# A change to a kernel

A Trainium2 kernel in Tile. Each change is traced through the code before it is run; then its result is given, and at the end why.

## The inputs

From the reference program:

~~~python
D_MODEL = 1024
BATCH = 1
SEQ = 1024
DEPTH = 1
DEC_BATCH = 8
DEC_SEQ = 16
PAST_LEN = 256
CHUNK = 64
D_MIX = D_MODEL
D_ATT = D_MIX // 2
HEAD_DIM = 64
N_HEADS = D_ATT // HEAD_DIM
D_CONV = D_MIX - D_ATT
CONV_WIDTH = 31
CONV_STATE = CONV_WIDTH - 1
D_FF = 2816
Q_BLOCK = 128
N_MOD = 9
EPS = 1e-6
D_IN = 3 * D_ATT + N_HEADS + 2 * D_CONV
kernel_name = "fox_conformer_hybrid_stream_step"
_first_inputs = setup_inputs
_narrow_inputs = setup_inputs
~~~

The reference program's inputs, by name, type and shape:

~~~text
x_prompt: float32 [1, 1024, 1024]
x_sample: float32 [8, 16, 1024]
c_prompt: float32 [1, 1024]
c_sample: float32 [8, 1024]
cache_k: float32 [1, 8, 256, 8, 64]
cache_v: float32 [1, 8, 256, 8, 64]
cache_logf: float32 [1, 8, 256, 8]
state_conv: float32 [1, 8, 30, 512]
w_ada: float32 [1, 1024, 9216]
b_ada: float32 [1, 9216]
g_ffn1: float32 [1, 1024]
w_up1: float32 [1, 1024, 5632]
w_down1: float32 [1, 2816, 1024]
g_mix: float32 [1, 1024]
w_in: float32 [1, 1024, 2568]
b_f: float32 [1, 8]
g_q: float32 [1, 64]
g_k: float32 [1, 64]
conv_w: float32 [1, 31, 512]
conv_b: float32 [1, 512]
conv_ln_g: float32 [1, 512]
conv_ln_b: float32 [1, 512]
w_out: float32 [1, 1024, 1024]
g_ffn2: float32 [1, 1024]
w_up2: float32 [1, 1024, 5632]
w_down2: float32 [1, 2816, 1024]
g_final: float32 [1, 1024]
~~~

## The kernel

This version passes the check below. Parts that the changes do not touch are left out, as marked.

~~~python
from contextlib import ExitStack
import concourse.bass as bass
import concourse.tile as tile
from concourse import mybir
from concourse._compat import with_exitstack
from concourse.masks import make_identity
F32 = mybir.dt.float32
F32R = mybir.dt.float32r
BF16 = mybir.dt.bfloat16
AF = mybir.ActivationFunctionType
ALU = mybir.AluOpType
AX = mybir.AxisListType
PSUM = bass.MemoryType.PSUM
DRAM = bass.MemoryType.DRAM
P = 128
D = 1024
KD = D // P
SEQ = 1024
NS = 8
TS = 16
NTOK = SEQ + NS * TS
C = 384
NC3 = NTOK // C
DFF = 2816
NF = DFF // P
H = 8
DH = 64
DA = H * DH
DC = 512
CW = 31
ST = CW - 1
PAST = 256
# ... lines 33 to 46 left out
):
    nc = tc.nc
    pe, act, dve, pool_e, sp = nc.tensor, nc.scalar, nc.vector, nc.gpsimd, nc.sync
    def open_pool(name, side, bufs=1, **kw):
        m = tc.tile_pool(name=name, bufs=bufs, side=side, reuse_waits="tile", **kw)
        return m, m.__enter__()
    def close_pool(m):
        m.__exit__(None, None, None)
    const = ctx.enter_context(tc.tile_pool(name="const", bufs=1, side="left"))
    xp = ctx.enter_context(tc.tile_pool(name="xp", bufs=1, side="left"))
    tp = ctx.enter_context(tc.tile_pool(name="tp", bufs=4, side="left"))
    dram = ctx.enter_context(tc.tile_pool(name="dram", bufs=1, space=DRAM))
    def tmp(n, name="tmp", p=P):
        t = tp.tile([P, 768], F32, tag="tmp", name=name)
# ... lines 61 to 70 stand in the diff
                t = self.pool.tile([P, WSL], F32, tag="raw", name="raw", bufs=3)
                v = t[:, :a * b].rearrange("p (a b) -> p a b", b=b)
                sp.dma_start(v, src)
                self.raw[self.nd] = t[:, :a * b]
                self.nd += 1
        def split(self, n):
            while self.ns < min(n, self.limit):
                self.dma(self.ns + 1)
                _, a, b = self.blocks[self.ns]
                raw = self.raw.pop(self.ns)
# ... lines 81 to 87 stand in the diff
                self.ns += 1
                self.dma(self.ns + 3)
        def take(self, i):
            self.split(i + 1)
            return self.hl.pop(i)
    def kpn(ap):
        return ap.rearrange("(k p) n -> p k n", p=P)
# ... lines 95 to 105 left out
        for kind, i in ffn_units():
# ... lines 107 to 116 left out
    for ct in range(4):
        for half in range(2):
# ... lines 119 to 125 left out
    for half in range(2):
        for n in range(4):
            blocks.append((kpn(w_out[half * 512:(half + 1) * 512, n * 256:(n + 1) * 256]), 4, 256))
    b_f2 = len(blocks)
    blocks += ffn_blocks(w_up2, w_down2)
    ws = Stream(blocks)
# ... lines 132 to 137 stand in the diff
    cw = const.tile([P, 4, CW], F32, name="cw")
    gqc = const.tile([P, 1], F32, name="gqc")
    gkb = const.tile([P, DH], F32, name="gkb")
    bfb = const.tile([P, H], F32, name="bfb")
    mods = const.tile([P, 72, 9], F32, name="mods")
    amod = const.tile([P, 3, KD, 9], F32, name="amod")
    hgate = const.tile([P, 2, KD, 9], F32, name="hgate")
    cst = const.tile([P, KD, 18], F32R, name="cst")
    xt = [xp.tile([P, KD, C], F32, name=f"x{c}") for c in range(NC3)]
    bada = vecs[:, 0:72]
    gnorm = [vecs[:, 72 + 8 * i:80 + 8 * i] for i in range(3)]
    convb, lng, lnb = (vecs[:, 96 + 4 * i:100 + 4 * i] for i in range(3))
    qd = dram.tile([NTOK, DA], F32, name="qd")
    kd = dram.tile([NTOK, DA], F32, name="kd")
# ... lines 152 to 160 stand in the diff
    ma, adp = open_pool("ada", "right")
# ... lines 162 to 183 stand in the diff
    pool_e.affine_select(out=maskd, in_=maskd, pattern=[[-1, P]], compare_op=ALU.is_ge, fill=NEG, base=0, channel_multiplier=1)
    def T(out, in_):
        pe.transpose(out, in_, ident[:in_.shape[0], :in_.shape[0]])
    act.activation(cwide, cwide, AF.Silu)
    pc = bank("pc")
    for k in range(KD):
# ... lines 190 to 206 stand in the diff
            for k in range(4):
                T(b[:, k * P:(k + 1) * P], t[:, (hf * 4 + k) * P:(hf * 4 + k + 1) * P])
            dst = xt[c][:, hf * 4:hf * 4 + 4, o * P:(o + 1) * P]
            src = b.rearrange("p (k t) -> p k t", t=P)
            if hf:
                act.copy(dst, src)
            else:
                dve.tensor_copy(dst, src)
    ADA_ORDER = [2, 0, 3, 1, 4, 5] + list(range(6, 18))
    def finish_mod(j):
        m, ks = j // 2, slice(4 * (j % 2), 4 * (j % 2) + 4)
        sl = mods[:, 4 * j:4 * j + 4, :]
        if m in (1, 4, 7):
            i = m // 3
            dve.scalar_tensor_tensor(
                amod[:, i, ks], sl, 1.0, gnorm[i][:, ks].unsqueeze(2).to_broadcast([P, 4, 9]), ALU.add, ALU.mult)
# ... lines 223 to 263 stand in the diff
                return False
# ... lines 265 to 271 stand in the diff
        for kk in range(1, 4):
            sq = tmp(768, "sq").rearrange("p (k t) -> p k t", t=C)
            act.activation(sq, x[:, 2 * kk:2 * kk + 2, :], AF.Square)
# ... lines 275 to 294 stand in the diff
                hi, lo = hh[c][:, kt, :n], hl[c][:, kt, :n]
                dve.scalar_tensor_tensor(t[:, k, :n], x[:, kt, :n], A[:, kt, 0:1], r[:, :n], ALU.mult, ALU.mult)
                act.activation(hi, t[:, k, :n], AF.Identity, bias=S[:, kt, 0:1])
                dve.scalar_tensor_tensor(lo, t[:, k, :n], S[:, kt, 0:1], r32(hi), ALU.add, ALU.subtract)
            if c == 2 and k2 % 2:
                ks = slice(2 * k2 - 2, 2 * k2 + 2)
                sh = [P, 4, NS, TS]
                t = tmp(512, "ts")
                t4 = t.rearrange("p (k s t) -> p k s t", k=4, t=TS)
                tk = t.rearrange("p (k t) -> p k t", k=4)
                dve.tensor_tensor(tk, x[:, ks, n:], r[:, n:].unsqueeze(1).to_broadcast([P, 4, P]), ALU.mult)
                dve.tensor_tensor(t4, t4, A[:, ks, 1:9].unsqueeze(3).to_broadcast(sh), ALU.mult)
# ... lines 307 to 315 stand in the diff
        pe.matmul(out, lhsT=wh, rhs=ml_, start=False, stop=False)
        pe.matmul(out, lhsT=wl, rhs=mh_, start=False, stop=last)
    def residual(c, dt, b, gate):
        xs = xt[c][:, dt, :]
        n = C if c < 2 else 256
        dve.scalar_tensor_tensor(xs[:, :n], b[:, :n], gate[:, dt, 0:1], xs[:, :n], ALU.mult, ALU.add)
        if c == 2:
            t = tmp(P, "rs")
            dve.tensor_tensor(
                t.rearrange("p (s t) -> p s t", t=TS), b[:, 256:C].rearrange("p (s t) -> p s t", t=TS),
                gate[:, dt, 1:9].unsqueeze(2).to_broadcast([P, NS, TS]), ALU.mult)
            dve.tensor_tensor(xs[:, 256:], xs[:, 256:], t, ALU.add)
    def glu_mm(c, w0, w1):
        pa, pb = bank("ua"), bank("ub")
# ... lines 330 to 342 stand in the diff
            dve.tensor_tensor(g32, pb[:, :C], sg, ALU.mult)
            cs = slice(c * C, (c + 1) * C)
# ... lines 345 to 405 stand in the diff
    usv = [t[:, ST + SEQ:].rearrange("p (s t) -> p s t", t=ST + TS) for t in u]
    mask_s = up_.tile([TS, H, TS], BF16, name="mask_s")
    sel = up_.tile([40, H, TS], F32, name="sel")
    pool_e.memset(mask_s, 0.0)
    pool_e.affine_select(out=mask_s, in_=mask_s, pattern=[[0, H], [1, TS]], compare_op=ALU.is_ge, fill=NEG, base=0, channel_multiplier=-1)
    pool_e.memset(sel, 0.0)
    pool_e.memset(sel[0:8], 1.0)
    pool_e.affine_select(out=sel[0:8], in_=sel[0:8], pattern=[[-1, H], [0, TS]], compare_op=ALU.is_equal, fill=0.0, base=0, channel_multiplier=1)
# ... lines 414 to 442 stand in the diff
    def glu(ct, c, w0, w1):
        pa, pb = glu_mm(c, w0, w1)
        sg = tmp(C, "sg")
# ... lines 446 to 448 left out
        if c == 2:
            dve.tensor_tensor(
                usv[ct][:, :, ST:], pa[:, 256:C].rearrange("p (s t) -> p s t", t=TS),
# ... lines 452 to 458 stand in the diff
        w = [ws.take(b_u + 2 * ct + i) for i in range(2)]
# ... lines 460 to 467 stand in the diff
        t = tmp(DC, "cst", ST)
# ... lines 469 to 484 stand in the diff
    def out_rows(flat, tt):
        return flat[0][tt * P:(tt + 1) * P] if tt < 8 else flat[1]
# ... lines 487 to 493 stand in the diff
        dve.reciprocal(z, z)
        dve.tensor_tensor(z, z, e, ALU.mult)
        dve.tensor_tensor(e, z, z, ALU.mult)
        dve.tensor_scalar(q, e, 1.0 / 17, 1.0 / 15, ALU.mult, ALU.add)
        for d in (13, 11, 9, 7, 5, 3, 1):
            dve.tensor_tensor(q, q, e, ALU.mult)
            dve.tensor_scalar(q, q, 1.0 / d, None, ALU.add)
        dve.scalar_tensor_tensor(q, z, 2.0, q, ALU.mult, ALU.mult)
# ... lines 502 to 507 stand in the diff
        for hf in range(2):
            b = bank("lfT")
            for i in range(4):
                T(b[:H, i * P:(i + 1) * P], lf[:, hf * 4 + i, :])
            t = tmp(512, "nf", H)
# ... lines 513 to 532 stand in the diff
                s = 2 * s2 + j
                dve.tensor_tensor_scan(tv[:, j, :PAST], one_row.to_broadcast([H, PAST]),
                                       b[:H, j * 256:(j + 1) * 256], 0.0, ALU.mult, ALU.subtract)
# ... lines 536 to 541 stand in the diff
        ws.split(i0 + 4)
        for tt in [8] + list(range(8)):
            c, o = divmod(tt, 3)
# ... lines 545 to 555 left out
            if cb < 2:
                act.copy(t, b[:, :256])
                if cb == 0:
                    dve.tensor_tensor(fl[:, tt, :], b[:, 256:264], bfb, ALU.add)
# ... lines 560 to 566 stand in the diff
                act.activation(rr, rr, AF.Sqrt, scale=1.0 / DH, bias=eps)
                dve.reciprocal(rr, rr)
                tv = t.rearrange("p (h d) -> p h d", h=4)
# ... lines 570 to 586 stand in the diff
    oth = op_.tile([P, 4, NTOK], F32R, name="oth")
    otl = op_.tile([P, 4, NTOK], F32R, name="otl")
    msp, sap = open_pool("sa", "left")
# ... lines 590 to 613 left out
    for src, dst in ((k8, kts), (q8, qts)):
# ... lines 615 to 651 left out
        st = sap.tile([P, 4], F32, tag="sst", name="sst", bufs=3)
# ... lines 653 to 679 left out
    def s_e(s):
        b = bank("sOT")
        T(b[:, :P], ovs[s])
        for j in range(2):
# ... lines 684 to 687 left out
            dve.tensor_sub(otl[rows, :, cols], src, r32(oth[rows, :, cols]))
    for n in range(NS + 4):
# ... lines 690 to 700 stand in the diff
    mat, ap_ = open_pool("at", "left")
    ld = {}
# ... lines 703 to 709 left out
    nfb, Qs, Kh, Vs = {}, {}, {}, {}
# ... lines 711 to 715 left out
        for hf in range(2):
# ... lines 717 to 724 left out
        Vs[h] = ap_.tile([P, 8, P], F32R, tag="Vs", name="Vs", bufs=2)
        cols = slice(j * DH, (j + 1) * DH)
        for hf in range(2):
# ... lines 728 to 759 left out
            st = ap_.tile([P, 4], F32, tag="st", name="st", bufs=6)
# ... lines 761 to 765 left out
    def st_b(h, j):
        t0, t1 = Tt.pop((h, 2 * j)), Tt.pop((h, 2 * j + 1))
        po = ps2.tile([P, 256], F32, tag="o", name="po", bufs=1)
        pend = None
        def pv(kt2, ph, pl):
            for kk in range(2):
# ... lines 772 to 778 stand in the diff
            for kk in range(2):
# ... lines 780 to 825 stand in the diff
            for ct in range(1, 4):
# ... lines 827 to 840 stand in the diff
                t = tmp(n, "lny")
                act.activation(t, acc[ct][:, a:a + n], AF.Silu, scale=lng[:, ct:ct + 1], bias=lnb[:, ct:ct + 1])
# ... lines 843 to 845 left out
            for a, n, t in parts:
                act.copy(th[:, a:a + n], t)
                dve.tensor_sub(tl[:, a:a + n], t, r32(th[:, a:a + n]))
# ... lines 849 to 873 stand in the diff
        for d2 in range(2):
            for c in range(NC3):
                b = bank("wo")
                cs = slice(c * C, (c + 1) * C)
                ds = slice(d2 * P, (d2 + 1) * P)
# ... lines 879 to 884 stand in the diff
    wo = [ws.take(b_out + 4 + n) for n in range(4)]
    for c in range(NC3):
        cs = slice(c * C, (c + 1) * C)
        for n in range(4):
            wh, wl = wo[n]
            for d2 in range(2):
                b = bank("wo")
                ds = slice(d2 * P, (d2 + 1) * P)
# ... lines 893 to 915 stand in the diff
            for hf in range(2):
# ... lines 917 to 924 stand in the diff
    close_pool(mps)
_INS = [
# ... lines 927 to 934 left out
def kernel(**inputs):
# ... lines 936 to 948 left out
    for i, shape in enumerate(_OUTS):
        args.append(nc.dram_tensor(f"out_{i}_dram", shape, F32, kind="ExternalOutput").ap())
# ... lines 951 to 954 left out
~~~

## The check

Each version is built for the chip and then run in the instruction-level simulator with its race detector on. The run must end, and the outputs must be finite and agree with the reference within bounds. A version can fail by a data race, a semaphore race, a deadlock, NaN or inf, wrong values, a read of memory that it has not written, or a refusal by the build. The simulator fills memory that was never written with NaN and refuses most reads of bytes that still belong to an earlier tile. Tile gives a tile its slot at its first write; tiles of one tag take their slots in the order in which the code first writes them, while other ready work may be reordered; a deadlock over slots is found when the kernel is built.

## Change 1, to the kernel above

~~~diff
--- before.py
+++ after.py
@@ -61,10 +61,25 @@
         return t[:p, :n]
     def r32(ap):
         return ap.bitcast(F32)
+    pending = []
+    def defer(n, f):
+        pending.append([n, f])
+    def tick():
+        for e in pending:
+            e[0] -= 1
+        due = [e for e in pending if e[0] <= 0]
+        for e in due:
+            pending.remove(e)
+        for _, f in due:
+            f()
+    def flush():
+        while pending:
+            tick()
     class Stream:
         def __init__(self, blocks):
             self.blocks, self.raw, self.hl = blocks, {}, {}
             self.nd = self.ns = 0
+            self.sub = dve
         def dma(self, n):
             while self.nd < min(n, self.limit):
                 src, a, b = self.blocks[self.nd]
@@ -81,7 +96,7 @@
                 hi = self.pool.tile([P, WSL], F32R, tag="wh", name="wh", bufs=4)
                 lo = self.pool.tile([P, WSL], F32R, tag="wl", name="wl", bufs=4)
                 act.copy(hi[:, :a * b], raw)
-                dve.tensor_sub(lo[:, :a * b], raw, r32(hi[:, :a * b]))
+                self.sub.tensor_sub(lo[:, :a * b], raw, r32(hi[:, :a * b]))
                 self.hl[self.ns] = tuple(
                     t[:, :a * b].rearrange("p (a b) -> p a b", b=b) for t in (hi, lo)
                 )
@@ -132,6 +147,7 @@
     ident = const.tile([P, P], F32, name="ident")
     identb = const.tile([P, P], BF16, name="identb")
     ones = const.tile([P, P], F32, name="ones")
+    onesr = const.tile([P, P], F32R, name="onesr")
     maskd = const.tile([P, P], BF16, name="maskd")
     eps = const.tile([P, 1], F32, name="eps")
     vecs = const.tile([P, 108], F32, name="vecs")
@@ -152,9 +168,12 @@
     vd = dram.tile([NTOK, DA], F32, name="vd")
     nfd = dram.tile([H, SEQ], F32, name="nfd")
     nfsd = dram.tile([H, NS, LK], F32, name="nfsd")
-    mps, ps = open_pool("ps", "left", bufs=8, space=PSUM)
+    mps, ps = open_pool("ps", "left", space=PSUM)
+    nb = 8
     def bank(name="b"):
-        return ps.tile([P, 512], F32, tag="b", name=name)
+        return ps.tile([P, 512], F32, tag="b", name=name, bufs=nb)
+    man = tc.manual_schedule(engines={mybir.EngineType.PE})
+    man.__enter__()
     mw, wp = open_pool("w1", "left")
     ws.pool, ws.limit = wp, b_out
     mh, hp = open_pool("h1", "left")
@@ -162,22 +181,31 @@
     mpro, pro = open_pool("pro", "right")
     xrows = [x_prompt[0, i * P:(i + 1) * P, :] for i in range(8)] + [x_sample.rearrange("s t d -> (s t) d")]
     cwide = pro.tile([9, D], F32, tag="cw", name="cwide")
-    vrow = pro.tile([108, P], F32, tag="vrow", name="vrow")
-    cwrow = pro.tile([CW, DC], F32, tag="cwrow", name="cwrow")
+    vrow = pro.tile([80, P], F32, tag="vrow", name="vrow")
+    vrow2 = adp.tile([28, P], F32, tag="vrow2", name="vrow2")
+    cst32 = pro.tile([P, KD, 9], F32, tag="cst32", name="cst32")
+    xin = {}
+    def load_x(i):
+        xin[i] = pro.tile([P, D], F32, tag="xin", name="xin", bufs=3)
+        sp.dma_start(xin[i], xrows[i])
+    def load_small():
+        for i, v in enumerate((g_mix, g_ffn2)):
+            sp.dma_start(vrow2[8 * i:8 + 8 * i, :], v[0].rearrange("(r p) -> r p", p=P))
+        for i, v in enumerate((conv_b, conv_ln_g, conv_ln_b)):
+            sp.dma_start(vrow2[16 + 4 * i:20 + 4 * i, :], v[0].rearrange("(r p) -> r p", p=P))
+        for j in range(2):
+            sp.dma_start(gqc[j * DH:(j + 1) * DH, :], g_q.rearrange("o d -> d o"))
+        sp.dma_start(gkb, g_k.to_broadcast([P, DH]))
+        sp.dma_start(bfb, b_f.to_broadcast([P, H]))
     sp.dma_start(cwide[0:1, :], c_prompt)
     sp.dma_start(cwide[1:9, :], c_sample)
+    for i in range(3):
+        load_x(i)
     sp.dma_start(vrow[0:72, :], b_ada[0].rearrange("(r p) -> r p", p=P))
-    for i, v in enumerate((g_ffn1, g_mix, g_ffn2)):
-        sp.dma_start(vrow[72 + 8 * i:80 + 8 * i, :], v[0].rearrange("(r p) -> r p", p=P))
-    for i, v in enumerate((conv_b, conv_ln_g, conv_ln_b)):
-        sp.dma_start(vrow[96 + 4 * i:100 + 4 * i, :], v[0].rearrange("(r p) -> r p", p=P))
-    sp.dma_start(cwrow, conv_w[0])
-    for j in range(2):
-        sp.dma_start(gqc[j * DH:(j + 1) * DH, :], g_q.rearrange("o d -> d o"))
-    sp.dma_start(gkb, g_k.to_broadcast([P, DH]))
-    sp.dma_start(bfb, b_f.to_broadcast([P, H]))
+    sp.dma_start(vrow[72:80, :], g_ffn1[0].rearrange("(r p) -> r p", p=P))
     make_identity(nc, ident)
     dve.memset(ones, 1.0)
+    dve.tensor_copy(onesr, ones)
     dve.memset(eps, EPS)
     dve.tensor_copy(identb, ident)
     pool_e.memset(maskd, 0.0)
@@ -190,17 +218,18 @@
         T(pc[:, k * 9:(k + 1) * 9], cwide[:, k * P:(k + 1) * P])
     pcv = pc[:, :72].rearrange("p (k s) -> p k s", s=9)
     act.copy(cst[:, :, 0:9], pcv)
+    dve.tensor_copy(cst32, pcv)
     dve.tensor_sub(cst[:, :, 9:18], pcv, r32(cst[:, :, 0:9]))
-    pv = bank("pv")
-    T(pv[:, :108], vrow)
-    for i in range(4):
-        T(pv[:, 128 + CW * i:128 + CW * (i + 1)], cwrow[:, i * P:(i + 1) * P])
-    act.copy(vecs, pv[:, :108])
-    dve.tensor_copy(cw, pv[:, 128:128 + 4 * CW].rearrange("p (c j) -> p c j", j=CW))
-    dve.tensor_scalar(gqc, gqc, DH ** -0.5, None, ALU.mult)
-    def load_x(i):
-        t = pro.tile([P, D], F32, tag="xin", name="xin", bufs=3)
-        sp.dma_start(t, xrows[i])
+    def place_vec():
+        pv = bank("pv")
+        T(pv[:, :80], vrow)
+        act.copy(vecs[:, :80], pv[:, :80])
+    def place_small():
+        pv = bank("pv")
+        T(pv[:, :28], vrow2)
+        act.copy(vecs[:, 80:], pv[:, :28])
+        dve.tensor_scalar(gqc, gqc, DH ** -0.5, None, ALU.mult)
+    def place_x(i, t):
         c, o = divmod(i, 3)
         for hf in range(2):
             b = bank("xb")
@@ -223,41 +252,92 @@
         elif m in (2, 8):
             dve.tensor_scalar(hgate[:, m // 8, ks], sl, 0.5, None, ALU.mult)
     ada_raw = {}
+    KORD = [6, 7, 0, 1, 2, 3, 4, 5]
     def ada_load(n):
         if n < 18 * KD and n not in ada_raw:
-            j, k = ADA_ORDER[n // KD], n % KD
+            j, k = ADA_ORDER[n // KD], KORD[n % KD]
             t = adp.tile([P, 512], F32, tag="araw", name="araw", bufs=3)
             sp.dma_start(t, w_ada[0, k * P:(k + 1) * P, j * 512:(j + 1) * 512])
             ada_raw[n] = t
-    def ada_gen():
-        pa = None
-        for n in range(18 * KD):
-            j, k = ADA_ORDER[n // KD], n % KD
-            for q in range(n, n + 3):
+    def ada_bulk(g, tag):
+        j = ADA_ORDER[g]
+        for n in range(g * KD, g * KD + 2):
+            ada_load(n)
+        t = hp.tile([P, 6, 512], F32, tag=tag, name="abulk")
+        sp.dma_start(t, kpn(w_ada[0, :6 * P, j * 512:(j + 1) * 512]))
+        for k in range(6):
+            ada_raw[g * KD + 2 + k] = t[:, k]
+    FULL = 2
+    NA = 18 * KD
+    ada_q, ada_t, ada_n, ada_p = [], [], [0], [None]
+    def ada_split():
+        n = ada_n[0]
+        ada_n[0] += 1
+        if n >= 4 * KD - 2:
+            for q in range(max(n, 4 * KD), n + 3):
                 ada_load(q)
-            raw = ada_raw.pop(n)
-            hi = adp.tile([P, 512], F32R, tag="ahi", name="ahi", bufs=3)
-            lo = adp.tile([P, 512], F32R, tag="alo", name="alo", bufs=3)
-            act.copy(hi, raw)
-            dve.tensor_sub(lo, raw, r32(hi))
-            if k == 0:
-                pa = bank("pa")
-            pe.matmul(pa[:18, :], lhsT=cst[:, k, :], rhs=hi, start=(k == 0), stop=False)
-            pe.matmul(pa[:18, :], lhsT=cst[:, k, :], rhs=lo, start=False, stop=(k == KD - 1))
-            if k == KD - 1:
-                ev = tmp(512, "ev", 18)
-                act.copy(ev, pa[:18, :])
-                pt = bank("pt")
-                for i in range(4):
-                    T(pt[:, i * 18:(i + 1) * 18], ev[:, i * P:(i + 1) * P])
-                ptv = pt[:, :72].rearrange("p (i s) -> p i s", s=18)
-                dst = mods[:, 4 * j:4 * j + 4, :]
-                dve.tensor_tensor(
-                    dst, ptv[:, :, 0:9], bada[:, 4 * j:4 * j + 4].unsqueeze(2).to_broadcast([P, 4, 9]), ALU.add)
-                dve.tensor_tensor(dst, ptv[:, :, 9:18], dst, ALU.add)
-                finish_mod(j)
-            yield
-    ada = ada_gen()
+        raw = ada_raw.pop(n)
+        if n < FULL * KD:
+            ada_q.append((n, raw, None))
+            return
+        hi = adp.tile([P, 512], F32R, tag="ahi", name="ahi", bufs=3)
+        lo = adp.tile([P, 512], F32R, tag="alo", name="alo", bufs=3)
+        act.copy(hi, raw)
+        dve.tensor_sub(lo, raw, r32(hi))
+        ada_q.append((n, hi, lo))
+    def ada_mm():
+        n, hi, lo = ada_q.pop(0)
+        j, k = ADA_ORDER[n // KD], KORD[n % KD]
+        first, last = n % KD == 0, n % KD == KD - 1
+        if first:
+            ada_p[0] = bank("pa")
+        pa = ada_p[0]
+        if lo is None:
+            r = 9
+            pe.matmul(pa[:r, :], lhsT=cst32[:, k, :], rhs=hi, start=first, stop=last)
+        else:
+            r = 18
+            pe.matmul(pa[:r, :], lhsT=cst[:, k, :], rhs=hi, start=first, stop=False)
+            pe.matmul(pa[:r, :], lhsT=cst[:, k, :], rhs=lo, start=False, stop=last)
+        if last:
+            ev = tmp(512, "ev", r)
+            act.copy(ev, pa[:r, :])
+            ada_t.append((j, r, ev))
+    def ada_tail():
+        j, r, ev = ada_t.pop(0)
+        pt = bank("pt")
+        for i in range(4):
+            T(pt[:, i * r:(i + 1) * r], ev[:, i * P:(i + 1) * P])
+        ptv = pt[:, :4 * r].rearrange("p (i s) -> p i s", s=r)
+        dst = mods[:, 4 * j:4 * j + 4, :]
+        dve.tensor_tensor(
+            dst, ptv[:, :, 0:9], bada[:, 4 * j:4 * j + 4].unsqueeze(2).to_broadcast([P, 4, 9]), ALU.add)
+        if r == 18:
+            dve.tensor_tensor(dst, ptv[:, :, 9:18], dst, ALU.add)
+        finish_mod(j)
+    def ada_step():
+        if ada_t:
+            ada_tail()
+        if ada_n[0] < NA:
+            ada_split()
+            if len(ada_q) > 2:
+                ada_mm()
+        elif ada_q:
+            ada_mm()
+        return ada_n[0] < NA or ada_q or ada_t
+    def ada_blocks(n):
+        for _ in range(n):
+            ada_split()
+            if len(ada_q) > 1:
+                ada_mm()
+    def ada_close():
+        while ada_q:
+            ada_mm()
+        ada_tail()
+    def ada_group():
+        ada_blocks(KD)
+        while ada_q:
+            ada_mm()
     def run(gen, n):
         for _ in range(n):
             if next(gen, "end") == "end":
@@ -265,7 +345,8 @@
         return True
     hh, hl = {}, {}
     rstd = {}
-    def norm_stats(c):
+    ssq = {}
+    def stats_a(c):
         x = xt[c]
         acc = tmp(768, "acc").rearrange("p (k t) -> p k t", t=C)
         act.activation(acc, x[:, 0:2, :], AF.Square)
@@ -275,20 +356,38 @@
             dve.tensor_tensor(acc, acc, sq, ALU.add)
         s1 = tmp(C, "s1")
         dve.tensor_tensor(s1, acc[:, 0], acc[:, 1], ALU.add)
+        ssq[c] = s1
+    rdiag = {}
+    def stats_b(c):
         b = bank("nb")
-        pe.matmul(b[:, :C], lhsT=ones, rhs=s1, start=True, stop=True)
-        r = tp.tile([P, C], F32, tag="rstd", name="rstd", bufs=3)
-        act.activation(r, b[:, :C], AF.Sqrt, scale=1.0 / D, bias=eps)
-        dve.reciprocal(r, r)
-        rstd[c] = r
-    def norm_apply(c, i):
+        s1 = ssq.pop(c)
+        for o in range(3):
+            pe.matmul(b[:, o:o + 1], lhsT=s1[:, o * P:(o + 1) * P], rhs=ones[:, 0:1], start=True, stop=True)
+        r3 = tp.tile([P, 4], F32, tag="r3", name="r3", bufs=2)[:, :3]
+        act.activation(r3, b[:, :3], AF.Sqrt, scale=1.0 / D, bias=eps)
+        dve.reciprocal(r3, r3)
+        rh = tp.tile([P, C], F32R, tag="rstd", name="rh", bufs=2)
+        rl = tp.tile([P, C], F32R, tag="rstd", name="rl", bufs=2)
+        for o in range(3):
+            sl = slice(o * P, (o + 1) * P)
+            act.activation(rh[:, sl], ident, AF.Copy, scale=r3[:, o:o + 1])
+            dve.scalar_tensor_tensor(rl[:, sl], ident, r3[:, o:o + 1], r32(rh[:, sl]), ALU.mult, ALU.subtract)
+        rdiag[c] = rh, rl
+    def stats_c(c):
+        b = bank("rb")
+        rh, rl = rdiag.pop(c)
+        pe.matmul(b[:, :C], lhsT=onesr, rhs=rh, start=True, stop=False)
+        pe.matmul(b[:, :C], lhsT=onesr, rhs=rl, start=False, stop=True)
+        rstd[c] = b[:, :C]
+    def norm_apply(c, i, part=range(4)):
         A = amod[:, i]
         S = mods[:, (3 * i) * 8:(3 * i + 1) * 8, :]
-        x, r = xt[c], rstd.pop(c)
-        hh[c] = hp.tile([P, KD, C], F32R, tag=f"hh{c}", name=f"hh{c}")
-        hl[c] = hp.tile([P, KD, C], F32R, tag=f"hl{c}", name=f"hl{c}")
+        x, r = xt[c], rstd[c]
+        if 0 in part:
+            hh[c] = hp.tile([P, KD, C], F32R, tag=f"hh{c}", name=f"hh{c}")
+            hl[c] = hp.tile([P, KD, C], F32R, tag=f"hl{c}", name=f"hl{c}")
         n = C if c < 2 else 256
-        for k2 in range(4):
+        for k2 in part:
             t = tmp(768, "t").rearrange("p (k t) -> p k t", t=C)
             for k in range(2):
                 kt = 2 * k2 + k
@@ -307,9 +406,6 @@
                 dve.tensor_tensor(t4, t4, S[:, ks, 1:9].unsqueeze(3).to_broadcast(sh), ALU.add)
                 act.copy(hh[c][:, ks, n:], tk)
                 dve.tensor_sub(hl[c][:, ks, n:], tk, r32(hh[c][:, ks, n:]))
-    def norm(c, i):
-        norm_stats(c)
-        norm_apply(c, i)
     def mm3(out, wk, mv, first, last):
         (wh, wl), (mh_, ml_) = wk, mv
         pe.matmul(out, lhsT=wh, rhs=mh_, start=first, stop=False)
@@ -330,13 +426,18 @@
         for b, (wh, wl) in ((pa, w0), (pb, w1)):
             for k in range(KD):
                 mm3(b[:, :C], (wh[:, k, :], wl[:, k, :]), (hh[c][:, k, :], hl[c][:, k, :]), k == 0, k == KD - 1)
+            tick()
         return pa, pb
-    def ffn(base, gate, fill, before_chunk, after_chunk):
+    def ffn(base, gate, after, first=None, middle=None):
         gt = {}
         units = ffn_units()
-        def up(ui, c):
-            i0 = base + 2 * ui
-            pa, pb = glu_mm(c, wts[i0], wts[i0 + 1])
+        wts = {}
+        def get(ui):
+            for i in (base + 2 * ui, base + 2 * ui + 1):
+                wts[i] = ws.take(i)
+            if units[ui][0] == "U":
+                gt[units[ui][1]] = tuple(gp.tile([P, NTOK], F32R, tag=t, name=t, bufs=3) for t in ("gh", "gl"))
+        def swiglu(ui, c, pa, pb):
             sg = tmp(C, "sg")
             act.activation(sg, pa[:, :C], AF.Silu)
             g32 = tmp(C, "g32")
@@ -345,61 +446,130 @@
             gh, gl = gt[units[ui][1]]
             act.copy(gh[:, cs], g32)
             dve.tensor_sub(gl[:, cs], g32, r32(gh[:, cs]))
-        wts = {}
-        def get(ui):
-            for i in (base + 2 * ui, base + 2 * ui + 1):
-                wts[i] = ws.take(i)
-            if units[ui][0] == "U":
-                gt[units[ui][1]] = tuple(gp.tile([P, NTOK], F32R, tag=t, name=t, bufs=3) for t in ("gh", "gl"))
+        def up(ui, c):
+            i0 = base + 2 * ui
+            swiglu(ui, c, *glu_mm(c, wts[i0], wts[i0 + 1]))
+        def down(ui, c, mid=None):
+            cs = slice(c * C, (c + 1) * C)
+            i = units[ui][1]
+            for dt in range(KD):
+                b = bank("d")
+                for fi in range(2):
+                    wh, wl = wts[base + 2 * ui + fi]
+                    gh, gl = gt[2 * i + fi]
+                    ds = slice(dt * P, (dt + 1) * P)
+                    mm3(b[:, :C], (wh[:, 0, ds], wl[:, 0, ds]), (gh[:, cs], gl[:, cs]), fi == 0, fi == 1)
+                residual(c, dt, b, gate)
+                if dt % 4 == 3:
+                    tick()
+                if mid:
+                    mid(c, dt)
         get(0)
         get(1)
         for c in range(NC3):
-            before_chunk(c)
-            for ui in range(2):
-                fill()
-                up(ui, c)
-        for ui, (kind, i) in enumerate(units):
-            if ui < 2:
-                continue
+            if c == 0 and first:
+                bs = [bank("ub") for _ in range(4)]
+                for k in range(KD):
+                    first(k)
+                    for i, b in enumerate(bs):
+                        wh, wl = wts[base + i]
+                        mm3(b[:, :C], (wh[:, k, :], wl[:, k, :]), (hh[c][:, k, :], hl[c][:, k, :]), k == 0, k == KD - 1)
+                first(KD)
+                for ui in range(2):
+                    swiglu(ui, c, *bs[2 * ui:2 * ui + 2])
+                first(KD + 1)
+            else:
+                for ui in range(2):
+                    up(ui, c)
+        n = len(units)
+        for ui in range(2, n - 2):
             get(ui)
             ws.split(base + 2 * ui + 4)
-            last = ui == len(units) - 1
             for c in range(NC3):
-                fill()
-                if kind == "U":
-                    up(ui, c)
-                else:
-                    cs = slice(c * C, (c + 1) * C)
-                    for dt in range(KD):
-                        b = bank("d")
-                        for fi in range(2):
-                            wh, wl = wts[base + 2 * ui + fi]
-                            gh, gl = gt[2 * i + fi]
-                            ds = slice(dt * P, (dt + 1) * P)
-                            mm3(b[:, :C], (wh[:, 0, ds], wl[:, 0, ds]), (gh[:, cs], gl[:, cs]), fi == 0, fi == 1)
-                        residual(c, dt, b, gate)
-                    if last:
-                        after_chunk(c)
+                (up if units[ui][0] == "U" else down)(ui, c)
+        get(n - 2)
+        get(n - 1)
+        up(n - 2, 0)
+        for c in range(NC3):
+            if c + 1 < NC3:
+                up(n - 2, c + 1)
+            if c + 2 == NC3:
+                ws.split(base + 2 * n + 2)
+            down(n - 1, c, middle)
+            after(c)
+    ada_bulk(0, "hh1")
+    ada_bulk(1, "hl1")
     for i in range(3):
-        load_x(i)
-    norm_stats(0)
-    run(ada, 4 * KD)
-    ws.dma(2)
+        place_x(i, xin[i])
+    stats_a(0)
     for i in range(3, 6):
         load_x(i)
-    ws.split(2)
-    norm_stats(1)
-    for i in range(6, 9):
-        load_x(i)
+    ws.dma(3)
+    ada_group()
+    place_vec()
+    stats_b(0)
+    ada_tail()
+    ada_group()
+    stats_c(0)
+    ada_tail()
+    for i in range(3, 6):
+        place_x(i, xin[i])
+    ws.split(1)
+    ada_bulk(2, "hh2")
+    ada_bulk(3, "hl2")
+    ws.split(4)
+    def chain(c, i):
+        stats_b(c)
+        def f():
+            stats_c(c)
+            norm_apply(c, i)
+        defer(1, f)
+    def first(k):
+        if k == 0:
+            norm_apply(0, 0, (0, 1))
+            stats_a(1)
+        elif k < 4:
+            ada_blocks((0, 2, 3, 3)[k])
+            if k == 2:
+                stats_b(1)
+        elif k == 4:
+            ada_close()
+            ada_blocks(KD)
+            ada_close()
+            norm_apply(0, 0, (2, 3))
+            stats_c(1)
+        elif k == KD:
+            norm_apply(1, 0)
+            for i in range(3):
+                place_x(6 + i, x2[:, i])
+        elif k == KD + 1:
+            load_small()
+            ada_tick()
+            stats_a(2)
+            defer(2, lambda: chain(2, 0))
+            defer(10, place_small)
+    def ada_tick():
+        if ada_n[0] < 6 * KD + 6:
+            ada_step()
+        if ada_step():
+            defer(1, ada_tick)
+    x2 = hp.tile([P, 3, D], F32, tag="hh2", name="x2")
+    for i in range(3):
+        sp.dma_start(x2[:, i], xrows[6 + i])
     close_pool(mpro)
     mg, gp = open_pool("g1", "right")
-    def first_norm(c):
-        if c == 2:
-            norm_stats(2)
-        norm_apply(c, 0)
-    ffn(0, hgate[:, 0], lambda: run(ada, 2), first_norm, norm_stats)
+    def next_norm(i, lag):
+        def f(c):
+            stats_a(c)
+            defer(lag[c], lambda: chain(c, i))
+        return f
+    ffn(0, hgate[:, 0], next_norm(1, (2, 2, 2)), first)
     close_pool(mg)
     close_pool(ma)
+    close_pool(mps)
+    mps, ps = open_pool("ps1", "left", space=PSUM)
+    nb = 6
+    ws.sub = pool_e
     mu, up_ = open_pool("u", "right")
     u = [up_.tile([P, ST + SEQ + NS * (ST + TS)], F32, tag=f"u{ct}", name=f"u{ct}") for ct in range(4)]
     acc = [up_.tile([P, NTOK], F32, tag=f"acc{ct}", name=f"acc{ct}") for ct in range(4)]
@@ -414,29 +584,38 @@
     for ct in range(4):
         pool_e.memset(u[ct][:, 0:ST], 0.0)
     for half in range(2):
-        st = tmp(DC, "st", 4 * ST)
-        sp.dma_start(st, state_conv[0, half * 4:(half + 1) * 4].rearrange("s t c -> (s t) c"))
+        sp.dma_start(acc[half][:4 * ST, :DC], state_conv[0, half * 4:(half + 1) * 4].rearrange("s t c -> (s t) c"))
+    cwrow = acc[2][:CW, :DC]
+    sp.dma_start(cwrow, conv_w[0])
+    def place_taps():
+        b = bank("cwT")
+        for ct in range(4):
+            T(b[:, CW * ct:CW * (ct + 1)], cwrow[:, ct * P:(ct + 1) * P])
+        act.copy(cw, b[:, :4 * CW].rearrange("p (c j) -> p c j", j=CW))
+    def old_states(half):
+        st = acc[half][:4 * ST, :DC]
         b = bank("stb")
         for ct in range(4):
             T(b[:, ct * 120:(ct + 1) * 120], st[:, ct * P:(ct + 1) * P])
         for ct in range(4):
             act.copy(usv[ct][:, half * 4:half * 4 + 4, 0:ST],
                      b[:, ct * 120:(ct + 1) * 120].rearrange("p (s t) -> p s t", t=ST))
+    defer(5, lambda: old_states(0))
+    defer(6, lambda: old_states(1))
+    defer(7, place_taps)
     sp.dma_start(s_sample[0, :, 0:ST - TS, :], state_conv[0, :, TS:ST, :])
     def conv_taps():
         for ct in range(4):
             av = acc[ct][:, SEQ:].rearrange("p (s t) -> p s t", t=TS)
+            cv = ps.tile([P, SEQ], F32, tag="cv", name="cv", bufs=1)
             for j in range(CW):
                 w = cw[:, ct, j:j + 1]
-                a0, u0 = acc[ct][:, :SEQ], u[ct][:, j:j + SEQ]
-                u1 = usv[ct][:, :, j:j + TS]
+                u0, u1 = u[ct][:, j:j + SEQ], usv[ct][:, :, j:j + TS]
                 if j == 0:
-                    dve.tensor_scalar(a0, u0, w, convb[:, ct:ct + 1], ALU.mult, ALU.add)
-                    yield
+                    dve.tensor_scalar(cv, u0, w, convb[:, ct:ct + 1], ALU.mult, ALU.add)
                     dve.tensor_scalar(av, u1, w, convb[:, ct:ct + 1], ALU.mult, ALU.add)
                 else:
-                    dve.scalar_tensor_tensor(a0, u0, w, a0, ALU.mult, ALU.add)
-                    yield
+                    dve.scalar_tensor_tensor(cv if j < CW - 1 else acc[ct][:, :SEQ], u0, w, cv, ALU.mult, ALU.add)
                     dve.scalar_tensor_tensor(av, u1, w, av, ALU.mult, ALU.add)
                 yield
     conv = conv_taps()
@@ -452,7 +631,6 @@
                 sg[:, 256:].rearrange("p (s t) -> p s t", t=TS), ALU.mult)
     uw = [[ws.take(b_u + 2 * ct + i) for i in range(2)] for ct in range(2)]
     for c in range(NC3):
-        norm_apply(c, 1)
         for ct in range(2):
             glu(ct, c, *uw[ct])
     for ct in range(2, 4):
@@ -460,8 +638,13 @@
         ws.split(b_u + 2 * ct + 4)
         for c in range(NC3):
             glu(ct, c, *w)
-            run(conv, 8)
+            run(conv, 5)
     def conv_states():
+        t2 = tmp(DC, "us2")
+        for ct in range(4):
+            act.copy(t2[:, ct * P:(ct + 1) * P].rearrange("p (s t) -> p s t", t=TS), usv[ct][:, :, ST:])
+        defer(2, lambda: conv_states_out(t2))
+    def conv_states_out(t2):
         b = bank("cs")
         for ct in range(4):
             T(b[:ST, ct * P:(ct + 1) * P], u[ct][:, SEQ:SEQ + ST])
@@ -469,16 +652,14 @@
         act.copy(t, b[:ST, :])
         sp.dma_start(s_prompt[0, 0], t)
         b = bank("cs2")
-        t2 = tmp(DC, "us2")
-        for ct in range(4):
-            act.copy(t2[:, ct * P:(ct + 1) * P].rearrange("p (s t) -> p s t", t=TS), usv[ct][:, :, ST:])
         for ct in range(4):
             T(b[:, ct * P:(ct + 1) * P], t2[:, ct * P:(ct + 1) * P])
         t = tmp(DC, "cst2")
         act.copy(t, b)
         for s in range(NS):
             sp.dma_start(s_sample[0, s, ST - TS:, :], t[s * TS:(s + 1) * TS, :])
-    fl = up_.tile([P, 9, H], F32, tag="fl", name="fl")
+    flw = up_.tile([P, P], F32, tag="fl", name="fl")
+    fl = flw[:, :9 * H].rearrange("p (a b) -> p a b", b=H)
     lf = up_.tile([P, 9, H], F32, tag="lf", name="lf")
     kflat = k_prompt[0, 0].rearrange("t h d -> t (h d)"), k_sample[0].rearrange("s t h d -> (s t) (h d)")
     vflat = v_prompt[0, 0].rearrange("t h d -> t (h d)"), v_sample[0].rearrange("s t h d -> (s t) (h d)")
@@ -487,7 +668,8 @@
     def log_sigmoid():
         sh = [P, 72]
         x = fl.rearrange("p a b -> p (a b)")
-        e, z, q = tmp(72, "e"), tmp(72, "z"), tmp(72, "q")
+        ezq = tmp(216, "ezq")
+        e, z, q = (ezq[:, 72 * i:72 * i + 72] for i in range(3))
         act.activation(e, x, AF.Abs)
         act.activation(e, e, AF.Exp, scale=-1.0)
         dve.tensor_scalar(z, e, 2.0, None, ALU.add)
@@ -502,6 +684,10 @@
         dve.scalar_tensor_tensor(lf.rearrange("p a b -> p (a b)"), x, 0.0, q, ALU.min, ALU.subtract)
         sp.dma_start(f_prompt[0, 0].rearrange("(i p) h -> p i h", p=P), lf[:, 0:8, :])
         sp.dma_start(f_sample[0].rearrange("s t h -> (s t) h"), lf[:, 8, :])
+    cl = up_.tile([P, PAST // P * NS * H], F32, tag="cl", name="cl")
+    clv = cl.rearrange("p (a s h) -> p a s h", a=PAST // P, s=NS)
+    for a in range(PAST // P):
+        sp.dma_start(clv[:, a], cache_logf[0, :, a * P:(a + 1) * P, :].rearrange("s p h -> p s h"))
     def cumulate():
         one_row = ones[0:H, 0:1]
         prev = 0.0
@@ -513,20 +699,17 @@
             dve.tensor_tensor_scan(t, one_row.to_broadcast([H, 512]), b[:H, :], prev, ALU.mult, ALU.subtract)
             sp.dma_start(nfd[:, hf * 512:(hf + 1) * 512], t)
             prev = t[:, 511:512]
-        cl = tmp(PAST // P * NS * H, "cl")
-        clv = cl.rearrange("p (a s h) -> p a s h", a=PAST // P, s=NS)
-        for a in range(PAST // P):
-            sp.dma_start(clv[:, a], cache_logf[0, :, a * P:(a + 1) * P, :].rearrange("s p h -> p s h"))
+            yield
+        bn = bank("lfs")
+        T(bn[:H, :P], lf[:, 8, :])
+        fn = up_.tile([H, P], F32, tag="fl", name="fn")
+        act.copy(fn, bn[:H, :P])
+        yield
         for s2 in range(NS // 2):
             b = bank("clT")
             for j in range(2):
                 for a in range(PAST // P):
                     T(b[:H, j * 256 + a * P:j * 256 + (a + 1) * P], clv[:, a, 2 * s2 + j, :])
-            if s2 == 0:
-                bn = bank("lfs")
-                T(bn[:H, :P], lf[:, 8, :])
-                fn = tmp(P, "fn", H)
-                act.copy(fn, bn[:H, :P])
             t = tmp(2 * LK, "nfs", H)
             tv = t.rearrange("h (s t) -> h s t", t=LK)
             for j in range(2):
@@ -536,6 +719,8 @@
                 dve.tensor_tensor_scan(tv[:, j, PAST:], one_row.to_broadcast([H, TS]), fn[:, s * TS:(s + 1) * TS],
                                        tv[:, j, PAST - 1:PAST], ALU.mult, ALU.subtract)
             sp.dma_start(nfsd[:, 2 * s2:2 * s2 + 2, :], tv)
+            yield
+    cum = cumulate()
     for cb, (c0, n) in enumerate(QKV):
         i0 = b_qkv + 2 * cb
         w = [ws.take(i0 + kq) for kq in range(2)]
@@ -560,7 +745,7 @@
                 sp.dma_start(out_rows(vflat, tt)[:, cols], t)
                 sp.dma_start(vd[rows, cols], t)
             else:
-                sq = up_.tile([P, DH], F32, tag="sq", name="sq", bufs=2)
+                sq = up_.tile([P, DH], F32, tag="sq", name="sq", bufs=1)
                 rr = up_.tile([P, 4], F32, tag="rr", name="rr", bufs=3)
                 for h in range(4):
                     act.activation(sq, b[:, h * DH:(h + 1) * DH], AF.Square, accum_out=rr[:, h:h + 1])
@@ -570,17 +755,18 @@
                 for h in range(4):
                     act.activation(tv[:, h], b[:, h * DH:(h + 1) * DH], AF.Copy, scale=rr[:, h:h + 1])
                 if cb < 4:
-                    dve.tensor_tensor(tv, tv, gkb.unsqueeze(1).to_broadcast([P, 4, DH]), ALU.mult)
+                    pool_e.tensor_tensor(tv, tv, gkb.unsqueeze(1).to_broadcast([P, 4, DH]), ALU.mult)
                     sp.dma_start(out_rows(kflat, tt)[:, cols], t)
                     sp.dma_start(kd[rows, cols], t)
                 else:
                     sp.dma_start(qd[rows, cols], t)
-            run(conv, 3)
+            run(conv, 1 + tt % 2)
+            tick()
+            if cb == 3:
+                run(cum, 1)
         if cb == 0:
             log_sigmoid()
             conv_states()
-        elif cb == 1:
-            cumulate()
     close_pool(mh)
     close_pool(mw)
     mo, op_ = open_pool("o", "right")
@@ -690,11 +876,12 @@
         for lag, f in enumerate((s_a, s_b, s_c, s_d, s_e)):
             if 0 <= n - lag < NS:
                 f(n - lag)
-        run(conv, 5)
+        run(conv, 4)
     while run(conv, 1):
         pass
     close_pool(msp)
     close_pool(mps)
+    man.__exit__(None, None, None)
     mps2, ps2 = open_pool("ps2", "left", space=PSUM)
     def bank2(name="b2", tag="b", bufs=3):
         return ps2.tile([P, 512], F32, tag=tag, name=name, bufs=bufs)
@@ -772,7 +959,7 @@
                 kt = 2 * kt2 + kk
                 lo = P if kt == 2 * j + 1 else 0
                 for m, pt in enumerate((ph, pl)):
-                    pe.matmul(po[:, lo:256], lhsT=Vs[h][:, kt, :], rhs=pt[:, kk * 256 + lo:(kk + 1) * 256],
+                    pe.matmul(po[:, lo:256], lhsT=Vs[h][:, kt, :], rhs=pt[:, kk * 256:(kk + 1) * 256 - lo],
                               start=kt == 0 and m == 0, stop=kt == 2 * j + 1 and m == 1)
         for kt2 in range(j + 1):
             b = bank2("pT")
@@ -780,46 +967,52 @@
                 kt = 2 * kt2 + kk
                 if kt <= 2 * j:
                     T(b[:, kk * 256:kk * 256 + P], t0[:, kt * P:(kt + 1) * P])
-                T(b[:, kk * 256 + P:(kk + 1) * 256], t1[:, kt * P:(kt + 1) * P])
+                o1 = kk * 256 + (P if kt <= 2 * j else 0)
+                T(b[:, o1:o1 + P], t1[:, kt * P:(kt + 1) * P])
             ph = ap_.tile([P, 512], F32R, tag="ph", name="ph", bufs=3)
             pl = ap_.tile([P, 512], F32R, tag="pl", name="pl", bufs=3)
             if kt2 < j:
                 act.copy(ph, b)
                 dve.tensor_sub(pl, b, r32(ph))
             else:
-                for sl in (slice(0, 256), slice(384, 512)):
-                    act.copy(ph[:, sl], b[:, sl])
-                    dve.tensor_sub(pl[:, sl], b[:, sl], r32(ph[:, sl]))
+                act.copy(ph[:, :384], b[:, :384])
+                dve.tensor_sub(pl[:, :384], b[:, :384], r32(ph[:, :384]))
             if pend:
                 pv(*pend)
             pend = (kt2, ph, pl)
         pv(*pend)
         hb = (h % 2) * DH
         rows = slice(hb, hb + DH)
-        t = tp.tile([P, C], F32, tag="rstd", name="ol", bufs=3)[:, :256]
+        t = tp.tile([P, C], F32, tag="rstd", name="ol", bufs=2)[:, :256]
         act.copy(t[:DH], po[DH:])
         o = ap_.tile([P, 256], F32, tag="o32", name="o32", bufs=2)
         dve.tensor_tensor(o[rows], po[:DH], t[:DH], ALU.add)
         cols = slice(2 * j * P, (2 * j + 2) * P)
         act.copy(oth[rows, h // 2, cols], o[rows])
         pool_e.tensor_sub(otl[rows, h // 2, cols], o[rows], r32(oth[rows, h // 2, cols]))
+    stages = [(h, j) for h in range(H) for j in range(4)]
+    LAG = 2
+    prep(0)
+    for n in range(len(stages) + LAG):
+        if n < len(stages):
+            h, j = stages[n]
+            st_a(h, j)
+            if j == 2 and h + 1 < H:
+                prep(h + 1)
+        if n >= LAG:
+            st_b(*stages[n - LAG])
+    close_pool(mat)
+    close_pool(mps2)
     yh, yl = [], []
     def ln_gen():
-        def chsum(c, get):
+        def chsum(c):
             sl = slice(c * C, (c + 1) * C)
             a = tmp(C, "lna")
-            dve.tensor_tensor(a, get(0, sl), get(1, sl), ALU.add)
-            dve.tensor_tensor(a, a, get(2, sl), ALU.add)
-            dve.tensor_tensor(a, a, get(3, sl), ALU.add)
-            b = bank2("lnb")
-            pe.matmul(b[:, :C], lhsT=ones, rhs=a, start=True, stop=True)
-            return b, sl
-        for c in range(NC3):
-            b, sl = chsum(c, lambda ct, sl: acc[ct][:, sl])
-            for ct in range(4):
-                dve.scalar_tensor_tensor(acc[ct][:, sl], b[:, :C], -1.0 / DC, acc[ct][:, sl], ALU.mult, ALU.add)
-            yield
-        for c in range(NC3):
+            dve.tensor_tensor(a, acc[0][:, sl], acc[1][:, sl], ALU.add)
+            dve.tensor_tensor(a, a, acc[2][:, sl], ALU.add)
+            dve.tensor_tensor(a, a, acc[3][:, sl], ALU.add)
+            return a
+        def chsq(c):
             sl = slice(c * C, (c + 1) * C)
             a = tmp(C, "lna")
             act.activation(a, acc[0][:, sl], AF.Square)
@@ -827,14 +1020,34 @@
                 q = tmp(C, "lnq")
                 act.activation(q, acc[ct][:, sl], AF.Square)
                 dve.tensor_tensor(a, a, q, ALU.add)
-            b = bank2("lnb")
+            return a
+        def total(a):
+            b = bank("lnb")
             pe.matmul(b[:, :C], lhsT=ones, rhs=a, start=True, stop=True)
+            return b
+        def center(c, a):
+            b = total(a)
+            sl = slice(c * C, (c + 1) * C)
+            for ct in range(4):
+                dve.scalar_tensor_tensor(acc[ct][:, sl], b[:, :C], -1.0 / DC, acc[ct][:, sl], ALU.mult, ALU.add)
+        def scale(c, a):
+            b = total(a)
+            sl = slice(c * C, (c + 1) * C)
             r = tmp(C, "lnr")
             act.activation(r, b[:, :C], AF.Sqrt, scale=1.0 / DC, bias=eps)
             dve.reciprocal(r, r)
             for ct in range(4):
                 dve.tensor_tensor(acc[ct][:, sl], acc[ct][:, sl], r, ALU.mult)
-            yield
+        prev = None
+        for head, tail in ((chsum, center), (chsq, scale)):
+            for c in range(NC3):
+                a = head(c)
+                if prev:
+                    prev[0](*prev[1:])
+                prev = (tail, c, a)
+                yield
+        prev[0](*prev[1:])
+        yield
         for ct in range(4):
             parts = []
             for a, n in ((0, 768), (768, C)):
@@ -849,25 +1062,15 @@
             yh.append(th)
             yl.append(tl)
             yield
-    stages = [(h, j) for h in range(H) for j in range(4)]
-    LAG = 2
-    prep(0)
-    for n in range(len(stages) + LAG):
-        if n < len(stages):
-            h, j = stages[n]
-            st_a(h, j)
-            if j == 2 and h + 1 < H:
-                prep(h + 1)
-        if n >= LAG:
-            st_b(*stages[n - LAG])
-    for _ in ln_gen():
-        pass
-    close_pool(mat)
-    close_pool(mps2)
-    mps, ps = open_pool("ps3", "left", bufs=8, space=PSUM)
+    man = tc.manual_schedule(engines={mybir.EngineType.PE})
+    man.__enter__()
+    mps, ps = open_pool("ps3", "left", space=PSUM)
+    nb = 8
+    ws.sub = dve
     mw, wp = open_pool("w2", "left")
     ws.pool, ws.limit = wp, len(blocks)
     gate2 = mods[:, 40:48, :]
+    ln = ln_gen()
     ws.split(b_out + 4)
     for n in range(4):
         wh, wl = ws.take(b_out + n)
@@ -879,6 +1082,8 @@
                 for k in range(4):
                     mm3(b[:, :C], (wh[:, k, ds], wl[:, k, ds]), (oth[:, k, cs], otl[:, k, cs]), k == 0, k == 3)
                 residual(c, 2 * n + d2, b, gate2)
+                if c != 1:
+                    run(ln, 1)
         ws.split(b_out + 5 + n)
     close_pool(mo)
     mh, hp = open_pool("h2", "left")
@@ -893,23 +1098,31 @@
                 for k in range(4):
                     mm3(b[:, :C], (wh[:, k, ds], wl[:, k, ds]), (yh[k][:, cs], yl[k][:, cs]), k == 0, k == 3)
                 residual(c, 2 * n + d2, b, gate2)
-        norm_stats(c)
+            tick()
+            if c == NC3 - 1:
+                ws.split(b_f2 + n + 1)
+        stats_a(c)
+        defer(3, lambda c=c: chain(c, 2))
     close_pool(mu)
     mg, gp = open_pool("g2", "right")
     gfb = gp.tile([P, D], F32, tag="gfb", name="gfb")
     yrows = [y_prompt[0, i * P:(i + 1) * P, :] for i in range(8)] + [y_sample.rearrange("s t d -> (s t) d")]
-    def final(c):
-        for o in range(3):
-            tt = 3 * c + o
-            st = gp.tile([P, 4], F32, tag="fst", name="fst", bufs=3)
-            bs = []
-            for hf in range(2):
+    def final(c, step):
+        if step == 0:
+            fin[c] = [(gp.tile([P, 4], F32, tag="fst", name="fst", bufs=3), []) for _ in range(3)]
+        if step < 2:
+            for o in range(3):
+                st, bs = fin[c][o]
                 b = bank("yb")
                 for k in range(4):
-                    T(b[:, k * P:(k + 1) * P], xt[c][:, hf * 4 + k, o * P:(o + 1) * P])
+                    T(b[:, k * P:(k + 1) * P], xt[c][:, step * 4 + k, o * P:(o + 1) * P])
                 sq = tmp(512, "fsq")
-                act.activation(sq, b, AF.Square, accum_out=st[:, hf:hf + 1])
+                act.activation(sq, b, AF.Square, accum_out=st[:, step:step + 1])
                 bs.append(b)
+            return
+        for o in range(3):
+            st, bs = fin[c][o]
+            tt = 3 * c + o
             dve.tensor_tensor(st[:, 2:3], st[:, 0:1], st[:, 1:2], ALU.add)
             act.activation(st[:, 2:3], st[:, 2:3], AF.Sqrt, scale=1.0 / D, bias=eps)
             dve.reciprocal(st[:, 3:4], st[:, 2:3])
@@ -917,8 +1130,16 @@
                 y = gp.tile([P, 512], F32, tag="yo", name="yo", bufs=3)
                 dve.scalar_tensor_tensor(y, bs[hf], st[:, 3:4], gfb[:, hf * 512:(hf + 1) * 512], ALU.mult, ALU.mult)
                 sp.dma_start(yrows[tt][:, hf * 512:(hf + 1) * 512], y)
+    fin = {}
+    def finish(c):
+        if c < NC3 - 1:
+            for step in range(3):
+                defer(1, lambda step=step: final(c, step))
     sp.dma_start(gfb, g_final.to_broadcast([P, D]))
-    ffn(b_f2, hgate[:, 1], lambda: None, lambda c: norm_apply(c, 2), final)
+    ffn(b_f2, hgate[:, 1], finish, middle=lambda c, dt: c == NC3 - 1 and dt == 5 and final(c, 0))
+    final(NC3 - 1, 1)
+    final(NC3 - 1, 2)
+    man.__exit__(None, None, None)
     close_pool(mg)
     close_pool(mh)
     close_pool(mw)
~~~

### Trace

1. The hunks, in order.
 - Helpers: a `pending` queue with `defer`/`tick`, and `self.sub` for the weight split.
 - Const: new `onesr` (512 B). PSUM: `bank` takes `bufs=nb`. PE goes under `manual_schedule`.
 - Prologue: `vrow` is split into 80 + 28 rows, with new `cst32`, `place_vec`, `place_small` and `place_x`.
 - Ada: bulk loads into tags `hh1`, `hl1`, `hh2`, `hl2`; separate split, matmul and tail; two groups in plain fp32.
 - Norm: `stats_a/b/c`, tag `rstd` at 2 bufs, new `r3`, and `rstd[c]` now in PSUM.
 - `ffn`: a k-interleaved first chunk, and the last up unit overlapped with the last down.
 - Conv: staging in `acc`, accumulator `cv` in PSUM, `nb = 6`.
 - QKV: `fl`/`fn` share a tag, `cl` is loaded early, `cumulate` is a generator, one multiply goes to Pool.
 - Attention: diagonal packing. LayerNorm moves into the output projection. `final` is split into steps.

2. Vectors. `vrow2` rows 0:16 take `g_mix` and `g_ffn2`, rows 16:28 the three conv vectors. `act.copy(vecs[:, 80:], pv[:, :28])` therefore matches `gnorm[1]` = 80:88 and `convb` = 96:100. `place_vec` runs before the first `ada_tail`, so `gnorm[0]` is present for j=2. Is `gnorm[1]` there in time? `place_small` is due at tick 10. Blocks taken stand at 32 + 2 steps = 34, rise by 2 a tick, and reach 54 at tick 10. Group 8 (j=8, m=4) ends at block 72, later.

3. Ada indexing. `KORD = [6, 7, 0, ...]` with `ada_raw[g * KD + 2 + k] = t[:, k]` gives position 2+k the rows of block k, so they agree. A bulk tile is 6×512 = 3072 words, equal to KD·C = 3072, and `x2` is 3×1024 = 3072. For n<16 the raw F32 tile meets `cst32` F32 with r=9; the tail then transposes 9 rows and skips the second add. Legal and consistent.

4. Can the early loads deadlock? `araw` has 3 buffers. Loads 0, 1, 8, 9 make the fourth wait for the matmul of n=0. That matmul needs `cst32`, `araw` 0 and PE work on `xin` 0..2, all loaded earlier on SP. Load 25 waits for the split of n=16. Even with SP held there, the weight raws 0..3 were issued by `ws.dma(3)` and by `ws.split(1)`, whose tail asks for block 3. So `ws.split(4)` and everything up to `first(1)` can proceed.

5. `x2` is written in code before the reads of the bulk tile in `hh2` (n=18..23). Does its DMA overwrite that tile? The slot is freed only after all accessors, so the DMA waits. Those accessors need weights 0..3, `hh2` and `ahi` slots freed by matmuls already in PE order. None needs an SP transfer issued after `x2`. The wait ends.

6. First chunk. Four `bs` banks, the bank of `rstd[0]`, `pa` and a transient `nb` or `pt` make at most 8. `norm_apply(0, 0, (0, 1))` needs kt 0..3, from j=2 and j=0, done. k=1,2,3 take 2+3+3 = 8 blocks (group 2), and k=4 takes group 3 before `norm_apply(0, 0, (2, 3))`. The matmul at k=4 follows it, so `hh[0]` is complete where read. `rstd[0]` is released by DVE operations ahead of `stats_c(1)`.

7. Is `hgate` ready for the first down unit? The unit list is left out, so the earliest case, unit 2, is taken. Chunks 1 and 2 of two units give 8 ticks. Group 4's tail is step 11 and group 5's is step 19; steps done by tick t are 2+2t. Step 11 lands at tick 5. Step 19 lands at tick 9, which is the `tick()` after dt=3, before dt=4 reads the second half. Exact, and it closes.

8. Norm mathematics. `b[m, o]` is the sum over partitions of `s1[:, o*128+m]`; `rh` and `rl` are diagonal, and `onesr.T @` them broadcasts the value. The three one-column matmuls with `start=True` share a bank. The Trainium skill's PSUM page says the flag clears bits and not data, and each group is finished, so the columns survive. Each later vector operation has one PSUM input. `rh` and `rl` fill both `rstd` slots; the next `stats_b` always follows the previous `stats_c`.

9. `tmp` with 4 buffers. The long holders are `s1` and `ev`. With `sg` and `g32` that makes 4. In `stats_a`, `acc`, `sq` and one held tile make 3. `t2` is held for 2 ticks in QKV, and LayerNorm holds one `a` with a new `a` and `q`. No point in the printed order requires a fifth.

10. Transition. After the first `ffn`, f for chunk 1 (1 tick) and `chain(2)` (2 ticks) are pending. In the u phase they fire at ticks 1, 2 and 3; chunk 1 begins after tick 4. `s1` and `rdiag` live in `tp`, and `bank` resolves the current `ps`, so no closed PSUM tile is read. PSUM is 6 banks plus `cv` of 4 KiB, 2 banks: 8. Bank use inside the sample stages is left out.

11. Conv. `old_states` at ticks 5 and 6 and `place_taps` at 7 precede the first `run(conv, 5)` after 12 ticks. Staging occupies `acc[0..2]` columns 0:512, written by conv only afterwards. `cv` is a VectorE fp32 tile, with `u0` in SBUF as the other input; the Trainium skill allows fp32 VectorE reads and writes of PSUM. Thirty taps run in the ct=2,3 loops, so ct=2 of `u` is complete before tap 62.

12. QKV. `fn` takes `fl`'s slot after `log_sigmoid` read it. `cum` has 7 yields and `cb == 3` runs it 9 times, so `nfd` and `nfsd` are filled. Pool's multiply has `tv` and `gkb`; `t` goes to DMA, so it is in SBUF. The Pool subtract in `Stream` is also all SBUF.

13. Attention packing: for kt=2j+1, `o1 = 256`, and the rhs is `pt[:, 256:384]`. For kt=2j, columns 0:128 and 128:256. The copy `[:, :384]` covers exactly what was transposed.

14. LayerNorm. Order: sum0; sum1, center0; sum2, center1; sq0, center2; sq1, scale0; sq2, scale1; scale2. Each square reads a centred chunk. There are 11 yields; the projection calls `run(ln, 1)` 4×2×2 = 16 times, so `yh` has 4 entries before use. The pool of `th` is left out, but its use after `close_pool(mat)` and `close_pool(mo)` is older than the change.

15. Weights and final. `ws.split(b_f2 + n + 1)` follows the last use of `wo[n]`, so a slot is free. `ws.split(base + 2 * n + 2)` follows `up(n - 2, 2)`. `finish(0)` runs three steps in one tick, after `pa`: 6 `yb` + `pa` = 7, then `pb` is 8. `final(2, 0)` at dt=5 reads dt 0..3, finished. `fst` slots were freed by step 2 of chunk 1.

16. Space. `up_` gains 224 + 512 − 256 = 480 B, const 512 B; `tp` loses 1536 B less the small `r3`. No growth in that phase.

17. No fault was found. The riskiest access is the `x2` write into `hh2` while the bulk tile is unread, closed by the slot release and by SP needs that all come earlier (steps 4, 5). What remains is `manual_schedule`, the closing of `mps` while left SBUF pools stay open, and bank use in left-out lines. The forecast is a pass.

Verdict before the run: it passes the check (chance of passing: 77 in 100).

### Result

The version passed the check.

## Why change 1 passed

A near version read memory that it had not written, or went out of bounds:

~~~text
RuntimeError: Attempt to read data for sbuf tensor hgate_79 (id: 19) accessed memory that's uninitialized
~~~

From that version to this one:

~~~diff
--- before.py
+++ after.py
@@ -550,4 +550,6 @@
             defer(10, place_small)
     def ada_tick():
+        if ada_n[0] < 6 * KD + 6:
+            ada_step()
         if ada_step():
             defer(1, ada_tick)
~~~

The tightest point is `residual` in the first `ffn`, which reads `gate[:, dt, 0:1]` of `hgate[:, 0]`. Those bytes exist only after `finish_mod(4)` and `finish_mod(5)`, run from `ada_step`. The first `ada_step` splits block 32. Matmuls trail by two, and a tail comes one step after its last matmul, so group 4 (j=4) ends at step 11 and group 5 (j=5) at step 19.

`glu_mm` ticks twice a call, so chunks 1 and 2 of two units give 8 ticks. With the added lines, t ticks give 2 + 2t steps. Step 11 falls in tick 5 and step 19 in tick 9, the `tick()` after dt=3 if unit 2 is a down unit. Even if unit 2 is a down unit, dt=4 is served just in time.

Without the lines, t ticks give 1 + t steps. If unit 2 is down, its first residual comes after 9 steps. If one more up unit comes first, that gives 14 ticks; dt=4 then follows tick 15 and 16 steps, still short of 19. Either order matches the message, which names `hgate`; the exact slice is likely, not stated. The deciding rule comes from the code and the message: in program order the write must precede the first read, because Tile cannot wait for a write emitted later.

On a chip. No chip run of this version is shown, and a pass in the simulator leaves that open.

The trace in hindsight. The forecast was right. Step 7 decided it: group 5's tail is step 19, two steps a tick reach 20 at tick 9, and in its case dt=4 comes next. Its choice of unit 2 as the earliest down unit was made without the left-out unit list, and is the strictest case. Step 11 is false in "the first `run(conv, 5)` after 12 ticks": `glu(2, 0)` adds two, so it is 14; the order it argued still holds. Recounts of 7 and 11 yields, 16 `run(ln, 1)` calls, 30 taps and 480 B agree. The pass settles, for the build and simulator, the doubts over `manual_schedule`, closing `mps` and bank use in left-out lines.

To carry over. When producer work is dripped out by a counter between consumer steps, count the steps emitted before each first read, pipeline lag included, for the earliest consumer order the buffers allow.
